# A change to a kernel

A Trainium2 kernel in Tile. Each change is traced through the code before it is run; then its result is given, and at the end why.

## The inputs

From the reference program:

~~~python
D_MODEL = 1024
BATCH = 1
SEQ = 512
DEPTH = 2
N_MIXERS = 2
N_SSD_LAYERS = (DEPTH + N_MIXERS - 1) // N_MIXERS
N_LRU_LAYERS = DEPTH // N_MIXERS
SSD_EXPAND = 2
SSD_D_INNER = SSD_EXPAND * D_MODEL
SSD_HEADDIM = 64
SSD_HEADS = SSD_D_INNER // SSD_HEADDIM
SSD_GROUPS = 4
SSD_HPG = SSD_HEADS // SSD_GROUPS
SSD_D_STATE = 128
SSD_CONV = 4
SSD_CHUNK = 128
SSD_CONV_DIM = SSD_D_INNER + 2 * SSD_GROUPS * SSD_D_STATE
SSD_IN_DIM = SSD_D_INNER + SSD_CONV_DIM + SSD_HEADS
LRU_WIDTH = 1280
LRU_HEADS = 10
LRU_BLOCK = LRU_WIDTH // LRU_HEADS
LRU_CONV = 4
LRU_C = 8.0
D_FF = 4 * D_MODEL
FFN_CONV = 3
EPS = 1e-6
N_EVEN = (DEPTH + 1) // 2
N_ODD = DEPTH // 2
HGRN_DIM = D_MODEL // 2
HGRN_HEAD_DIM = 128
HGRN_HEADS = HGRN_DIM // HGRN_HEAD_DIM
HGRN_CHUNK = 64
S5_DIM = D_MODEL - HGRN_DIM
S5_GROUP = 16
S5_GROUPS = S5_DIM // S5_GROUP
S5_STATE = 64
S5_DT_MIN = 1e-3
S5_DT_MAX = 1e-1
EVEN_IN = 4 * HGRN_DIM + S5_DIM
MLA_HEADS = 8
MLA_Q_RANK = 384
MLA_KV_RANK = 256
def setup_inputs(seed=0):
    out = dict(first_inputs(seed))
    for name, value in second_inputs(seed + 1).items():
        if name != "x":
            out[name + "_2"] = value
    return out
def setup_inputs(seed=0):
    import zlib
    import numpy as np
    out = dict(_drawn_inputs(seed))
    spreads = {}
    factors = {'ssd_conv_b': 3.292,
     'lru_b_gx': 8.0,
     'lru_b_ga': 8.0,
     'lru_b_out': 3.267,
     'ffn_conv_b': 3.815,
     'norm_mix_g_2': 6.161,
     'norm_ffn_g_2': 5.36,
     'final_norm_g_2': 8.309,
     'hgrn_lb_logits_2': 3.295,
     'hgrn_norm_g_2': 8.0,
     's5_a_re_2': 64.0,
     's5_a_im_2': 64.0,
     's5_log_dt_2': 64.0,
     's5_b_re_2': 64.0,
     's5_b_im_2': 64.0,
     's5_c_re_2': 64.0,
     's5_c_im_2': 64.0,
     's5_b_glu_2': 46.584,
     'mla_q_norm_g_2': 8.0,
     'mla_kv_norm_g_2': 8.0,
     'ffn_conv_b_2': 7.817}
    for name, (base, spread) in spreads.items():
        noise = np.random.default_rng([zlib.crc32(name.encode()), seed]).standard_normal(out[name].shape)
        drawn = base * np.exp(spread * noise) if base else spread * noise
        out[name] = __import__('jax').numpy.asarray(drawn.astype(out[name].dtype))
    for name, factor in factors.items():
        out[name] = (out[name] * factor).astype(out[name].dtype)
    return out
~~~

## The kernel

This version passes the check below. Parts that the changes do not touch are left out, as marked.

~~~python
import numpy as np
import concourse.bass as bass
import concourse.tile as tile
from concourse import mybir
from concourse.masks import make_identity
F32 = mybir.dt.float32
F32R = mybir.dt.float32r
I32 = mybir.dt.int32
AF = mybir.ActivationFunctionType
ALU = mybir.AluOpType
AX = mybir.AxisListType
PSUM = bass.MemoryType.PSUM
DRAM = bass.MemoryType.DRAM
P = 128
T = 512
# ... lines 16 to 34 left out
def _up(w, js):
    kt = w.shape[0] // P
# ... lines 37 to 53 left out
        self.at, self.parts, self.n = {}, [], 0
    def add(self, name, a):
        self.at[name] = (self.n, a.shape[1])
        self.parts.append(a)
        self.n += a.shape[1]
def layout(i):
# ... lines 60 to 88 left out
    v.add("s5d", _cols(i["s5_d_2"][0]))
    v.add("s5bg", _cols(i["s5_b_glu_2"][0]))
# ... lines 91 to 108 left out
def weights(i, used):
# ... lines 110 to 119 left out
    lin = _up(w, list(range(10, 20)) + list(range(10)))
# ... lines 121 to 130 left out
    parts.update(ein=_chunks(w, kj, 8), glu=_down(i["s5_w_glu_2"][0], _groups(4)),
# ... lines 132 to 146 left out
    for l in range(2):
        for st, nf, wu, wd in ((l, FF1, "ffn_w_up", "ffn_w_down"), (2 + l, FF2, "ffn_w_in_2", "ffn_w_out_2")):
# ... lines 149 to 151 left out
            parts.update({f"up{st}": _up(i[wu][l], js), f"down{st}": _down(i[wd][l], G_FF[nf])})
# ... lines 153 to 155 left out
class Pool:
    def __init__(self, pool, allocs):
        self.pool, self.allocs = pool, allocs
    def tile(self, shape, dt, name, tag=None, bufs=None):
        kw = {k: v for k, v in (("tag", tag), ("bufs", bufs)) if v is not None}
        t = self.pool.tile(shape, dt, name=name, **kw)
        if tag is not None:
            self.allocs.setdefault((id(self), tag), []).append(t.tensor.name)
        return t
class Chunk:
    def __init__(self, halves):
        self.halves = halves
    def blk(self, n):
# ... lines 169 to 171 left out
class Weights:
# ... lines 173 to 176 left out
    def load(self):
# ... lines 178 to 186 left out
    def _half(self):
        c, h = self.c, self.done
        i = h // 2
        if h % 4 == 0 and h:
            self.load()
# ... lines 192 to 195 left out
        if e[0] == "a":
            c.nc.scalar.copy(hi, r)
# ... lines 198 to 200 left out
        self.halves.append((hi, lo))
        self.done += 1
    def ahead(self, n):
        while self.done < min(n, 2 * self.n):
            self._half()
    def next(self, name):
        i = len(self.used)
        self.used.append((name, self.count.get(name, 0)))
        self.count[name] = self.count.get(name, 0) + 1
        self.ahead(2 * i + 2 + self.look)
        return Chunk(self.halves[2 * i:2 * i + 2])
class Flow:
    def __init__(self):
        self.t, self.q, self.n = 0.0, [], 0
    def spawn(self, gen, prio, delay=0.0, cond=None):
        self.q.append([prio, self.n, gen, self.t + delay, cond])
        self.n += 1
    def run(self):
        while self.q:
            ok = [e for e in self.q if e[4] is None or e[4]()]
# ... lines 221 to 225 left out
            try:
                r = next(e[2])
# ... lines 228 to 233 left out
def build(tc, nc, aps, at, stages):
# ... lines 235 to 238 left out
    with ExitStack() as st:
        def pool(name, bufs=1, space=None, **kw):
            if space is not None:
                kw["space"] = space
            return Pool(st.enter_context(tc.tile_pool(name=name, bufs=bufs, **kw)), c.allocs)
# ... lines 244 to 251 left out
        V, A, G, PE = nc.vector, nc.scalar, nc.gpsimd, nc.tensor
        W = Weights(c, aps["w"])
# ... lines 254 to 257 left out
        for k in range(KD):
            (nc.scalar if k < 3 else nc.sync).dma_start(x[k], aps["xT"][:, k])
            if k == 2:
                W.load()
        nc.sync.dma_start(vec[:, 16:], aps["vec"][:, 16:])
        def vc(name, j=0, n=1):
            o, m = at[name]
            assert j + n <= m
            return vec[:, o + j:o + j + n]
# ... lines 267 to 275 left out
        FULL = slice(0, T)
        def tmp(name, w=T, dt=F32):
            return wk.tile([P, w], dt, name=name, tag="t")
        def mmps(tag="mm"):
            if tag == "mm":
                return mmpool.tile([P, T], F32, name=tag, tag=tag)
            return c.ps.tile([P, T], F32, name=tag, tag=tag, bufs=c.psb[tag])
        def tt(o, a, b, op=ALU.mult, eng=None):
            (eng or V).tensor_tensor(o, a, b, op=op)
# ... lines 285 to 291 left out
        def proj(ps, ch, xs, k0=0):
            n = len(xs)
            for k in range(n):
                mm3(ps, ch.blk(k0 + k), xs[k], k == 0, k == n - 1)
        def split_to(hi, lo, src):
            A.copy(hi, src)
            V.tensor_tensor(lo, src, hi.bitcast(F32), op=ALU.subtract)
            return hi, lo
        def split(pl, src, name, bufs=1):
# ... lines 301 to 312 left out
        def log_exp():
            tc.keep_in_program_order(A.preload_act_table_set("natural_log_exp_and_others"))
        def inv_rms(r, s, n, sl=FULL, eps=None, load=True):
            if load:
                log_exp()
            ps = mmps("ax")
            PE.matmul(ps[:, sl], lhsT=ones, rhs=s[:, sl], start=True, stop=True)
            A.activation(r[:, sl], ps[:, sl], AF.Ln, scale=1.0 / n, bias=epsb if eps is None else eps)
            A.activation(r[:, sl], r[:, sl], AF.Exp, scale=-0.5)
        def new_s():
            return rpool.tile([P, T], F32, name="S", tag="S")
        def new_r():
            return rpool.tile([P, T], F32, name="R", tag="R")
        def rstd(tiles, n, eps=None, eng=None, r=None):
            s, r = new_s(), new_r() if r is None else r
            for k, t in enumerate(tiles):
                add_square(s, t, k, eng=eng)
            inv_rms(r, s, n, eps=eps)
            return r
        class Entry:
            def __init__(self, gain):
                self.gain, self.xs, self.s, self.r = gain, [None] * KD, new_s(), None
                self.squared = False
            def put(self, k, sl=FULL, square=True):
                gk = vc(self.gain, k)
                if self.xs[k] is None:
                    self.xs[k] = (main.tile([P, T], F32R, name=f"xh{k}", tag=f"xh{k}"),
                                  main.tile([P, T], F32R, name=f"xl{k}", tag=f"xl{k}"))
                hi, lo = self.xs[k]
                A.activation(hi[:, sl], x[k][:, sl], AF.Identity, scale=gk)
# ... lines 343 to 347 left out
            def norm(self, load=True):
                if self.r is None:
                    if not self.squared:
                        for k in range(KD):
                            add_square(self.s, x[k], k, eng=G)
                    self.r = new_r()
                    inv_rms(self.r, self.s, KD * P, load=load)
                return self.r
        def down(name, hs, acc, first=None):
            n = len(hs)
            per = 8 // n
            for j in range(KD):
                if j % per == 0:
                    ch = W.next(name)
                ps = mmps(c.dn)
                proj(ps, ch, hs, k0=(j % per) * n)
                if first is None:
# ... lines 365 to 368 left out
        def copy_first(a, ps, j):
            A.copy(a, ps)
        def drain(gen):
            for _ in gen:
                pass
        def post_end(name, hs, acc, gpost, nxt, units, xo=None):
            n = len(hs)
            per = 8 // n
            W.look = 0
            log_exp()
            c.dn = "dn" if "dn" in c.psb else "ax"
            chs = [W.next(name) for _ in range(n)]
            s, r = new_s(), new_r()
            def dn(j, h):
                sl = HALF[h]
                ps = mmps(c.dn)
                for k in range(n):
                    mm3(ps[:, sl], chs[j // per].blk((j % per) * n + k), cut(hs[k], sl), k == 0, k == n - 1)
                tt(acc[j][:, sl], ps[:, sl], acc[j][:, sl], ALU.add)
                add_square(s, acc[j], j, sl)
            def newx(k, h):
# ... lines 390 to 392 left out
                V.scalar_tensor_tensor(x[k][:, sl], t[:, sl], vc(gpost, k), (xo or x)[k][:, sl],
# ... lines 394 to 399 left out
            inv_rms(r, s, KD * P, HALF[0], load=False)
# ... lines 401 to 404 left out
            uc = [W.next(u) for u in units]
            up = [mmps() for _ in units]
            for k in range(KD):
                for u, ps in zip(uc, up):
                    mm3(ps[:, HALF[0]], u.blk(k), cut(nxt.xs[k], HALF[0]), k == 0, k == KD - 1)
                if k == 1:
                    inv_rms(r, s, KD * P, HALF[1], load=False)
            for k in range(KD):
                newx(k, 1)
            for u, ps in zip(uc, up):
                for k in range(KD):
                    mm3(ps[:, HALF[1]], u.blk(k), cut(nxt.xs[k], HALF[1]), k == 0, k == KD - 1)
            W.look = 2
            return up
        def res_end(name, hs, nxt):
            n = len(hs)
            per = 8 // n
            for j in range(KD):
                if j % per == 0:
                    ch = W.next(name)
                ps = mmps(c.dn)
                proj(ps, ch, hs, k0=(j % per) * n)
# ... lines 427 to 429 left out
        def final_end(name, hs):
            n = len(hs)
            per = 8 // n
            W.look = 0
            log_exp()
            c.dn = "dn" if "dn" in c.psb else "ax"
            chs = [W.next(name) for _ in range(n)]
            s, r = new_s(), new_r()
            def dn(j, h):
                sl = HALF[h]
                ps = mmps(c.dn)
                for k in range(n):
                    mm3(ps[:, sl], chs[j // per].blk((j % per) * n + k), cut(hs[k], sl), k == 0, k == n - 1)
                tt(x[j][:, sl], ps[:, sl], x[j][:, sl], ALU.add)
                add_square(s, x[j], j, sl)
            def outs(h):
                sl = HALF[h]
                for k in range(0, KD, 2):
                    o = tmp("o").rearrange("p (j t) -> p j t", j=2)
                    for j in range(2):
                        V.scalar_tensor_tensor(o[:, j], x[k + j][:, sl], vc("final", k + j), r[:, sl],
# ... lines 451 to 456 left out
            inv_rms(r, s, KD * P, HALF[0], load=False)
# ... lines 458 to 460 left out
            inv_rms(r, s, KD * P, HALF[1], load=False)
            outs(1)
        def conv(name, src, nt, w, b):
            o = tmp(name)
            A.activation(o, src[:, nt - 1:], AF.Identity, scale=w[nt - 1], bias=b)
# ... lines 466 to 472 left out
        def softplus(out, v, w, sign=1.0):
            u = tmp("spu", w)
            V.scalar_tensor_tensor(u, v, -1.0, v, op0=ALU.mult, op1=ALU.max)
            A.activation(u, u, AF.Exp, scale=-1.0)
# ... lines 477 to 488 left out
        def token_major(pl, r):
            pt = mmps("ax")
            for q in range(4):
                PE.transpose(pt[:, q * 32:q * 32 + 32], r[:32, q * P:q * P + P], ident[:32, :32])
            rt = pl.tile([P, 4], F32, name="rt")
            V.tensor_copy(rt, pt[:, :P].rearrange("p (q e) -> p q e", e=32)[:, :, 0])
            return rt
        def ssd(pl, ent, pre, fin):
            NT = 24
            acc = x
            xs = ent.xs
# ... lines 500 to 509 left out
            V.tensor_scalar(cwh, vc("scw", 0, 5 * NT), 0.5, None, op0=ALU.mult)
            def sm(name, dt=F32, w=P):
                return pl.tile([P, w], dt, name=name)
            dt, da, dtdec, etot = sm("dt"), sm("da"), sm("dtdec"), sm("etot")
            dah, dal = sm("dah", F32R), sm("dal", F32R)
# ... lines 515 to 520 left out
            def dts(dtT):
                pt = mmps("ax")
# ... lines 523 to 525 left out
                tt(v.rearrange("p (q h) -> p q h", q=4), pt[:, :P].rearrange("p (q h) -> p q h", q=4),
                   vc("dtb", 0, 32).unsqueeze(1).to_broadcast([P, 4, 32]), ALU.add)
                softplus(dt, v, P)
                ea = tmp("ea", 32)
                A.activation(ea, vc("alog", 0, 32), AF.Exp)
# ... lines 531 to 536 left out
                pd = mmps("ax")
# ... lines 538 to 543 left out
                pc = mmps("ax")
# ... lines 545 to 549 left out
                A.copy(ecsh, ecs[:32])
# ... lines 551 to 556 left out
            def conv_silu(pad, ch, name, bufs):
# ... lines 558 to 560 left out
                A.activation(th, o, AF.Tanh)
# ... lines 562 to 566 left out
            def bcs(g, B, C, out):
                pb = mmps("ax")
# ... lines 569 to 571 left out
                A.copy(Bt, pb)
                pcb = mmps("ax")
# ... lines 574 to 585 left out
            def core(g, qd, bc, xc, zs, gated):
# ... lines 587 to 589 left out
                for q2 in range(2):
                    px = mmps("ax")
# ... lines 592 to 602 left out
                def seg(q):
                    h0 = q * 32 + 8 * g + 4 * qd
                    pg = mmps("ax")
# ... lines 606 to 618 left out
                ent_ = pl.tile([P, 3, 256], F32, name="ent", tag="ent", bufs=2)
                for q in range(3):
                    if q % 2 == 0:
                        pst = mmps("ax")
# ... lines 623 to 625 left out
                    if q == 0:
                        A.copy(ent_[:, 0], d)
# ... lines 628 to 633 left out
                sc.append(seg(1))
                yield 0.5, 1.0
                py = [mmps("y") for _ in range(2)]
                for q in range(4):
# ... lines 638 to 641 left out
                    if q < 2:
                        sc.append(seg(q + 2))
                    yield 1.4, 0.5
                for jj in range(2):
                    j = 2 * qd + jj
                    ch = 4 * g + j
                    po = mmps("ax")
# ... lines 649 to 651 left out
                    pe = mmps("ax")
# ... lines 653 to 655 left out
                    A.copy(be[:, P:], pe[:, P:])
                    tt(be[:, P:], po[:, P:], be[:, P:])
                    y = tmp("yy")
                    V.scalar_tensor_tensor(y, xc[jj], vc("sd", ch), py[jj], op0=ALU.mult, op1=ALU.add)
# ... lines 660 to 664 left out
                    gated.append(zs[jj])
# ... lines 666 to 671 left out
                inv_rms(rg, sums[g], 4 * P, eps=eps4)
                yield 0.9, 4.0, lambda: st_.downs >= g
                hs = []
                for j in range(4):
                    n = tmp("yn")
                    V.scalar_tensor_tensor(n, gated[j], vc("snorm", 4 * g + j), rg, op0=ALU.mult, op1=ALU.mult)
                    hs.append(split(pl, n, "hs", bufs=4))
# ... lines 679 to 689 left out
            def unit(tag="mm"):
                ps = mmps(tag)
                proj(ps, W.next("sin"), xs)
                return ps
            def dense():
                pd = unit()
                pre = [unit(), unit()]
                R[0] = ent.norm()
                pre += [unit("y"), unit("y")]
# ... lines 699 to 702 left out
                pre = [pad_in(ps) for ps in pre]
                def one():
                    if pre:
                        return pre.pop(0), 0.0
# ... lines 707 to 709 left out
                for g in range(4):
# ... lines 711 to 718 left out
                    for qd in range(2):
# ... lines 720 to 722 left out
                        for j in range(2):
                            ps, d = one()
                            xc.append(conv_silu(ps, 4 * g + 2 * qd + j, "xc", 5))
                            yield d, 0.0
                        for j in range(2):
# ... lines 728 to 731 left out
                            A.activation(th, z, AF.Tanh, scale=0.5)
                            zt = pl.tile([P, T], F32, name="zs", tag="zs", bufs=7)
                            V.scalar_tensor_tensor(zt, th, 1.0, z, op0=ALU.add, op1=ALU.mult)
                            zs.append(zt)
# ... lines 736 to 740 left out
            for k in range(KD):
                t = pl.tile([P, T], F32, name="xo", tag="zs" if k < 7 else "xc", bufs=7 if k < 7 else 5)
                nc.scalar.dma_start(t, kept[:, k])
                xo.append(t)
            return fin("sout", st_.hs, acc, "norm_mix_post0", xo)
        def lru(pl, ent, pre, fin):
            acc = [pl.tile([P, T], F32, name=f"acc{j}") for j in range(KD)]
            NH = 10
            xs = ent.xs
            flow = Flow()
            pre = list(pre)
            def more(n):
                for _ in range(n):
                    ps = mmps("ax")
                    proj(ps, W.next("lin"), xs)
                    pre.append(ps)
            more(1)
            r = ent.norm()
            more(2)
            psp, nsp = pl.tile([P, NH], F32, name="psp"), pl.tile([P, NH], F32, name="nsp")
            softplus(psp, vc("lam", 0, NH), NH, sign=-1.0)
# ... lines 762 to 764 left out
            V.tensor_scalar(lneg.rearrange("p (h t) -> p h t", t=3),
                            vc("lbin", 10, NH).unsqueeze(2).to_broadcast([P, NH, 3]), -1.0, None, op0=ALU.mult)
            tt(lcb, vc("lcw", 0, NH), vc("lcw", NH, NH), ALU.add)
            for t_ in (2, 3):
                tt(lcb, lcb, vc("lcw", NH * t_, NH), ALU.add)
            tt(lcb, lcb, vc("lbin", 10, NH))
            tt(lcb, lcb, vc("lcb", 0, NH), ALU.add)
            hb = pl.tile([P, 2 * NH], F32, name="hb")
            V.tensor_scalar(hb, vc("lbg", 0, 2 * NH), 0.5, None, op0=ALU.mult)
            hseq, held, done = {}, [None], [0]
            def unit():
                if pre:
                    return pre.pop(0)
                ps = mmps()
                proj(ps, W.next("lin"), xs)
                return ps
            def gates(pair, xb, xbs):
                hold = []
                for h in pair:
                    if h % 4 == 0:
                        held[0] = W.next("lg")
                    for n in range(2):
                        ps = mmps("ax")
                        mm3(ps, held[0].blk(2 * (h % 4) + n), xbs[h], True, True)
                        gt = tmp("gt")
                        A.activation(gt, ps, AF.Tanh, scale=0.5, bias=hb[:, NH * n + h:NH * n + h + 1])
                        hold.append(gt)
                gx, ga = hold[0::2], hold[1::2]
                ths, ats = [], []
                for n, h in enumerate(pair):
                    th = tmp("th")
                    A.activation(th, ga[n], AF.Tanh, scale=psp[:, h:h + 1], bias=psp[:, h:h + 1])
                    V.scalar_tensor_tensor(gx[n], gx[n], 1.0, xb[h], op0=ALU.add, op1=ALU.mult)
                    ths.append(th)
                for n, h in enumerate(pair):
                    a_ = tmp("at")
                    A.activation(a_, ga[n], AF.Exp, scale=nsp[:, h:h + 1], bias=nsp[:, h:h + 1])
                    ats.append(a_)
                for n, h in enumerate(pair):
                    A.activation(ths[n], ths[n], AF.Sqrt, scale=0.25)
# ... lines 805 to 811 left out
            def dense():
                for p in range(0, NH, 2):
                    xb, xbs = {}, {}
                    yield 0.0, 0.0, lambda: done[0] >= p // 2 - 1
                    for h in (p, p + 1):
# ... lines 817 to 820 left out
                        o = conv("co", pad, 4, [vc("lcw", NH * t_ + h) for t_ in range(4)], lcb[:, h:h + 1])
# ... lines 822 to 825 left out
                for q, grp in enumerate((range(4), range(4, 8), range(8, 10))):
                    hs = []
                    for h in grp:
# ... lines 829 to 831 left out
                        A.activation(t, t, AF.Gelu_apprx_tanh, bias=vc("lbin", h))
                        yield 5.2, 0.0, lambda: h in hseq
                        tt(t, t, hseq[h])
                        hs.append(split(pl, t, "hs", bufs=7))
                    if prev is not None:
# ... lines 837 to 839 left out
            def bias_first(a, ps, j):
                A.activation(a, ps, AF.Identity, bias=vc("lbout", j))
# ... lines 842 to 846 left out
        def parts_2pi():
            left, out = TWOPI, []
            for _ in range(3):
                e = np.floor(np.log2(left)) - 7
                p = np.floor(left / 2.0 ** e) * 2.0 ** e
                out.append(float(p))
                left -= p
            return out + [float(left)]
        def sincos(sin, cos, ang, k):
# ... lines 856 to 862 left out
            A.activation(k, ang, AF.Sin, scale=0.5)
            tt(k, k, k)
            V.tensor_scalar(cos, k, -2.0, 1.0, op0=ALU.mult, op1=ALU.add)
        NG = 32
        s5t = dram.tile([4, P, 3584], F32, name="s5t")
        kpad = dram.tile([NG, 16, 240], F32, name="kpad")
        def s5_tables(pl):
            def sm(name, w=NG):
                return pl.tile([P, w], F32, name=name)
            sa = sm("sa", 3 * NG)
            nc.scalar.dma_start(sa, aps["s5a"])
            ar, ai, ld = sa[:, :NG], sa[:, NG:2 * NG], sa[:, 2 * NG:]
            sgn, nsgn = sm("sgn", 1), sm("nsgn", 1)
# ... lines 876 to 883 left out
            dt, mag, rho8 = sm("dt5"), sm("mag"), sm("rho8")
            A.activation(dt, ld, AF.Exp)
            t0, t1 = sm("t0"), sm("t1")
            tt(t0, ar, dt)
            A.activation(mag, t0, AF.Exp)
            A.activation(rho8, t0, AF.Exp, scale=8.0)
            tt(t0, ai, dt)
            si, co = sm("si"), sm("co")
            sincos(si, co, t0, t1)
            yield
            pwr, pwi = sm("pwr", 9 * NG), sm("pwi", 9 * NG)
            rvr, rvi = sm("rvr", 8 * NG), sm("rvi", 8 * NG)
# ... lines 896 to 911 left out
            den, xr = sm("den"), sm("xr")
# ... lines 913 to 918 left out
            cre, cim = sm("cre"), sm("cim")
# ... lines 920 to 933 left out
            uc, us = sm("uc", 6 * NG), sm("us", 6 * NG)
            c0, s0 = co, si
            for n in range(8):
                if n < 2:
                    cn, sn = sm(f"c_{n}"), sm(f"s_{n}")
# ... lines 939 to 953 left out
            for m in range(4):
# ... lines 955 to 983 left out
                H, W_ = big("HD", 1152), big("W_", 1152)
                tt(r4(H, 8), pw4(rvr, 8), f4(bb, 8), eng=G)
# ... lines 986 to 991 stand in the diff
                        PE.transpose(pt[:, e * P:e * P + P], H[:, (4 * hf + e) * P:(4 * hf + e) * P + P], ident)
                    el = tmp("el")
                    A.copy(el, pt)
# ... lines 995 to 997 left out
                tt(r4(D, 9), pw4(pwr, 9), f4(C, 9), eng=G)
                tt(r4(W_, 9), pw4(pwi, 9), f4(C2, 9), eng=G)
# ... lines 1000 to 1005 stand in the diff
                    a_, q_ = 32 * (g % 4), (g // 4) * P
                    PE.matmul(pk[a_:a_ + 32, q_:q_ + P], lhsT=bbp[:, g], rhs=D3[:, g, :P], start=True, stop=True)
                ks = tmp("ks", 256)
                A.copy(ks, pk[:, :256])
# ... lines 1010 to 1027 left out
                for n, t in enumerate((tc_, ts_, rho)):
                    nc.scalar.dma_start(s5t[m][:, 2048 + n * T:2048 + n * T + T], t)
                yield
# ... lines 1031 to 1038 stand in the diff
            V.tensor_copy(swap[:, 64:], ident[:, :64])
            lb, lb1 = sm("lb", 4), sm("lb1", 4)
            m0, e0, e1 = sm("m0", 4), sm("e0", 4), sm("e1", 4)
            tt(m0, vc("hlb0", 0, 4), vc("hlb1", 0, 4), ALU.max)
            tt(e0, vc("hlb0", 0, 4), m0, ALU.subtract)
            A.activation(e0, e0, AF.Exp)
            tt(e1, vc("hlb1", 0, 4), m0, ALU.subtract)
            A.activation(e1, e1, AF.Exp)
# ... lines 1047 to 1057 stand in the diff
            live, ready, ph = [0], [False], [0, 0, 0]
            def v3(a):
                return a.rearrange("p (g h) -> p g h", g=8)
            def unit():
                if pre:
                    return pre.pop(0)
                ps = mmps()
                proj(ps, W.next("ein"), xs)
                return ps
            vt = [pl.tile([P, T], F32, name=f"v{q}") for q in range(4)]
            def dense():
                for m in range(4):
                    ps = unit()
                    uj = tmp("uj")
# ... lines 1072 to 1080 stand in the diff
                        k = 2 * kk + k2
                        wh, wl = ch.halves[k2]
                        for q in range(4):
                            xh, xl = cut(xs[k], slice(q * P, q * P + P))
                            PE.matmul(pv[q], lhsT=xh, rhs=wh, start=k == 0, stop=False)
                            PE.matmul(pv[q], lhsT=xl, rhs=wh, start=False, stop=False)
# ... lines 1087 to 1092 stand in the diff
                for h in range(4):
                    yield 0.0, 0.0, lambda: live[0] < 2
                    live[0] += 1
                    t = []
                    for n in range(3):
# ... lines 1098 to 1100 left out
                        t.append(p)
                        if n == 0:
                            gate(h, p)
                        yield 5.2, 0.0
                    flow.spawn(head(h, *t), 0, 3.0)
# ... lines 1106 to 1115 stand in the diff
                b3 = b.rearrange("p (n t) -> p n t", t=64)
                kc = tmp("kc")
                tt(kc.rearrange("p (n t) -> p n t", t=64), b3[:, :, 63:64].to_broadcast([P, 8, 64]), b3, ALU.subtract)
                eb = f
                A.activation(eb, b, AF.Exp)
                kd = pl.tile([P, T], F32, name="kd", tag="kd", bufs=2)
                A.activation(kd, b, AF.Exp, scale=-1.0)
                A.activation(kc, kc, AF.Exp)
                tt(kd, kd, key)
                tt(kc, kc, key)
                keys[h] = (eb, kd, kc)
            def head(h, f, q, g):
# ... lines 1128 to 1135 stand in the diff
                kt = tmp("kt")
                A.copy(kt, pt)
                pa = mmps("ax")
# ... lines 1139 to 1141 left out
                at_ = pl.tile([P, T], F32, name="att", tag="att", bufs=1)
                A.copy(at_, pa)
                a3 = at_.rearrange("p (n t) -> p n t", t=P)
# ... lines 1145 to 1165 stand in the diff
                    PE.matmul(po[:, s], lhsT=vt[blk][:, h * P:h * P + P], rhs=at_[:, s], start=True, stop=False)
                    for n in (2 * blk, 2 * blk + 1):
                        if n:
                            s = slice(n * 64, n * 64 + 64)
                            PE.matmul(po[:, s], lhsT=st[:, n - 1], rhs=q[:, s], start=False, stop=n % 2 == 1)
                o = tmp("o")
# ... lines 1172 to 1181 stand in the diff
                if h == 1:
                    flow.spawn(down("eout", hs[:2], x), 6, 4.0, lambda: sent[0] == 4)
                yield 0.9, 0.0
            def s5(m):
                yield 0.0, 0.0, lambda: ph[0] >= m
# ... lines 1187 to 1192 left out
                yield 0.0, 0.0, lambda: ph[1] >= m
# ... lines 1194 to 1197 left out
                pX = mmps("ax")
                for g in range(8):
                    PE.matmul(pX[:, g * 64:g * 64 + 64], lhsT=W1[:, g * P:g * P + P], rhs=up[:, g],
                              start=True, stop=True)
# ... lines 1202 to 1208 stand in the diff
                Tm = pl.tile([P, 8, P], F32, name="Tm", tag="Tm", bufs=1)
                for j in range(8):
                    nc.sync.dma_start(Tm[j * 16:j * 16 + 16],
                                        kpad[8 * m:8 * m + 8, :, 112 - 16 * j:240 - 16 * j].rearrange("g h n -> h g n"))
                def swapped(a):
                    p = mmps("ax")
# ... lines 1215 to 1218 left out
                tt(X2, p, ts_)
                tt(X, X, tc_, eng=G)
# ... lines 1221 to 1227 stand in the diff
                tt(Sc, Sc, tc_, eng=G)
                St = tmp("St")
                S3 = v3(St)
# ... lines 1231 to 1237 stand in the diff
                    PE.matmul(d, lhsT=Tm[:, g], rhs=up[:, g], start=True, stop=False)
                    PE.matmul(d, lhsT=D3[:, g], rhs=S3[:, g], start=False, stop=True)
                y_ = tmp("ys")
                A.copy(y_, pY)
                ph[2] = m + 1
# ... lines 1243 to 1245 left out
                yield 3.5, 4.0
                yj = tmp("yj")
# ... lines 1248 to 1261 stand in the diff
                        ch = W.next("glu")
# ... lines 1263 to 1270 stand in the diff
                    yield from down("eout", ys, x)
                    sent[0] = 4
# ... lines 1273 to 1276 left out
        def mla(pl, ent, pre, fin):
            SC = 192 ** -0.5
            xs = ent.xs
# ... lines 1280 to 1303 left out
            def unit():
                ps = mmps()
                proj(ps, W.next("oin"), xs)
                if r[0] is None:
                    r[0] = ent.norm()
                return ps
            def down_in(g, n, out):
                for k in range(n):
# ... lines 1312 to 1314 left out
                    out.append(t)
            def lat_norm(g, out):
                n = len(out)
                rr = rstd(out, n * P, r=keep("r" + g))
                sp = []
                for k, t in enumerate(out):
                    gk = vc(g, k)
                    hi, lo = keep(f"{g}h{k}", dt=F32R), keep(f"{g}l{k}", dt=F32R)
                    A.activation(hi, t, AF.Identity, scale=gk)
                    V.scalar_tensor_tensor(lo, t, gk, hi.bitcast(F32), op0=ALU.mult, op1=ALU.subtract)
                    sp.append((hi, lo))
                return sp, rr
            def rotary(t, o):
                p = mmps("ax")
# ... lines 1329 to 1333 left out
            vt = [keep(f"v{q}", 1024) for q in range(4)]
            kr = keep("krr")
            hs, live, done = [None] * 8, [0], [0]
            def latent_out(state, name, sp, rr, tag, bufs):
                if state[0] is None or state[2] == state[1]:
                    state[0], state[2] = W.next(name), 0
                ps = mmps()
                proj(ps, state[0], sp, k0=state[2] * len(sp))
                state[2] += 1
                o = keep(tag, tag=tag, bufs=bufs)
                tt(o, ps, rr)
                return o
            def dense():
                lkv, lq = [], []
                for k in range(2):
# ... lines 1349 to 1351 left out
                    lkv.append(t)
                    yield 5.2, 0.0
                for k in range(3):
# ... lines 1355 to 1357 left out
                    lq.append(t)
# ... lines 1359 to 1366 left out
                rt = token_major(pl, rkv)
                ch = [W.next("ukv"), W.next("ukv")]
                for hf in range(2):
                    for q in range(4):
# ... lines 1371 to 1377 left out
                        A.activation(vt[q][:, hf * T:hf * T + T], ps, AF.Identity, scale=rt[:, q:q + 1])
# ... lines 1379 to 1397 left out
            def attend(h, qn, qr, kn):
                e = 64 * (h % 2)
                po = []
                def scores(i):
                    n = (i + 1) * P
                    b = slice(i * P, n)
                    ps = mmps("ax")
# ... lines 1405 to 1411 left out
                    A.activation(p[:, :n], ps[:, :n], AF.Exp, scale=SC, bias=mx, accum_out=sm_)
# ... lines 1413 to 1415 left out
                def turn(i, p):
                    n = (i + 1) * P
                    pt = mmps("ax")
                    for j in range(i + 1):
                        PE.transpose(pt[:, j * P:j * P + P], p[:, j * P:j * P + P], ident)
                    A.copy(p[:, :n], pt[:, :n])
                def values(i, p):
                    if not po:
                        po.append(mmps("ax"))
                    for j in range(i + 1):
                        PE.matmul(po[0][:, i * P:i * P + P], lhsT=vt[j][:, h * P:h * P + P],
# ... lines 1427 to 1440 left out
                A.copy(o, po)
# ... lines 1442 to 1452 left out
        def ffn(pl, ent, pre, fin, n, side=None):
# ... lines 1454 to 1461 left out
            xs, pre = ent.xs, list(pre)
            def convd(ps, ch, nm):
                pad = padded("p" + nm, 3)
                tt(pad[:, 2:], ps, r)
                return conv("c" + nm, pad, 3, [vc(cw, t * nch + ch) for t in range(3)], vc(cb, ch))
            def unit(tag="mm"):
                ps = mmps(tag)
                proj(ps, W.next(f"up{n}"), xs)
                return ps
            while len(pre) < 3:
                pre.append(unit())
            pre.append(unit("dn"))
            r = ent.norm()
            pre += [unit("dn"), unit("dn")]
            def up(b):
                pa, pb = pre.pop(0) if pre else unit(), pre.pop(0) if pre else unit()
                a = convd(pa, b, "a")
                act = tmp("act")
                if block == 1:
                    u = convd(pb, FF1 + b, "b")
                    A.activation(act, a, AF.Gelu_apprx_tanh)
# ... lines 1483 to 1488 left out
            prev = None
            for q, grp in enumerate(G_FF[nb]):
# ... lines 1491 to 1499 stand in the diff
            if side is not None:
                drain(side)
# ... lines 1502 to 1504 left out
        GAIN = {"ssd": "norm_mix_pre0", "ffn0": "norm_ffn_pre0", "lru": "norm_mix_pre1", "ffn1": "norm_ffn_pre1",
                "even": "norm_mix_g_20", "ffn2": "norm_ffn_g_20", "mla": "norm_mix_g_21", "ffn3": "norm_ffn_g_21"}
        UNITS = {"ffn2": ["up2"] * 3, "ffn0": ["up0"] * 3, "lru": ["lin"] * 3, "ffn1": ["up1"] * 3, "even": ["ein"] * 3}
        BANKS = {"ssd": dict(ax=3, y=2), "lru": dict(ax=5), "even": dict(ax=5), "mla": dict(ax=5)}
        PLAN = {"lru": ("vg",)}
        ent, pre = Entry(GAIN[stages[0]]), []
        for k in range(KD):
            ent.put(k, square=False)
        for n, s in enumerate(stages):
            nxt = Entry(GAIN[stages[n + 1]]) if n + 1 < len(stages) else None
            def fin(name, hs, acc=None, gpost=None, xo=None):
                if acc is not None:
                    return post_end(name, hs, acc, gpost, nxt, UNITS[stages[n + 1]], xo)
                if nxt is not None:
                    return res_end(name, hs, nxt)
                return final_end(name, hs)
            W.plan = PLAN.get(s, ("av",))
            c.psb = BANKS.get(s, dict(ax=2, dn=3))
            c.dn = "dn" if "dn" in c.psb else "mm"
            with tc.tile_pool(name=s, bufs=1, reuse_waits="tile") as sb, \
                    tc.tile_pool(name=s + "ps", bufs=1, space=PSUM, reuse_waits="tile") as ps:
                pl, c.ps = Pool(sb, c.allocs), Pool(ps, c.allocs)
                keep.append((pl, c.ps))
                if s.startswith("ffn"):
                    side = s5_tables(pl) if s == "ffn1" else None
                    pre = ffn(pl, ent, pre, fin, int(s[3]), side)
                else:
                    pre = {"ssd": ssd, "lru": lru, "even": even, "mla": mla}[s](pl, ent, pre, fin)
            ent = nxt
    return W.used
def in_order(tc, nc, allocs):
# ... lines 1536 to 1540 left out
    for names in allocs.values():
        w = [first[n] for n in names if n in first]
        for a, b in zip(w[:-1], w[1:]):
# ... lines 1544 to 1546 left out
def kernel(**inputs):
# ... lines 1548 to 1550 left out
    arrays, at = layout(inputs)
    nc = bacc.Bacc("TRN2", target_bir_lowering=False, num_devices=1)
    aps = {n: nc.dram_tensor(n, a.shape, mybir.dt.from_np(a.dtype), kind="ExternalInput").ap()
           for n, a in arrays.items()}
    aps["w"] = nc.dram_tensor("w", (N_CHUNKS, P, 1024), F32, kind="ExternalInput").ap()
    aps["out"] = nc.dram_tensor("out", (P, KD, T), F32, kind="ExternalOutput").ap()
# ... lines 1557 to 1562 left out
~~~

## The check

Each version is built for the chip and then run in the instruction-level simulator with its race detector on. The run must end, and the outputs must be finite and agree with the reference within bounds. A version can fail by a data race, a semaphore race, a deadlock, NaN or inf, wrong values, a read of memory that it has not written, or a refusal by the build. The simulator fills memory that was never written with NaN and refuses most reads of bytes that still belong to an earlier tile. Tile gives a tile its slot at its first write; tiles of one tag take their slots in the order in which the code first writes them, while other ready work may be reordered; a deadlock over slots is found when the kernel is built. The race detector takes semaphore waits and drains, with what follows from them, as order. Queue order serves between TensorE's matmuls and transposes, except in the row-tile case below; on another engine it does not order a compute instruction's write after an earlier compute instruction's read, whatever the distance. It also counts as data races, when nothing orders them, two engines on one PSUM bank and 32-partition quadrant, reads included; two matmuls from different row tiles of one tiling mode into one bank and quadrant; and two Pool instructions in which different Q7 cores both read or both write the same 16 partitions, the cores being counted from each operand's start partition. A wait on an engine's compute instruction covers its earlier compute instructions. Most reads of SBUF or PSUM bytes last written under another tensor's name are refused, padding included.

## Change 1, to the kernel above

~~~diff
--- before.py
+++ after.py
@@ -986,6 +986,8 @@
                 tt(r4(W_, 8), pw4(rvi, 8), f4(bb2, 8), eng=G)
                 tt(H[:, :1024], H[:, :1024], W_[:, :1024], ALU.add, eng=G)
                 yield
+                yield
+                yield
                 for hf in range(2):
                     pt = mmps("ax")
                     for e in range(4):
@@ -1000,6 +1002,8 @@
                 tt(D, D, W_, ALU.subtract, eng=G)
                 D3 = v3(D)
                 nc.scalar.dma_start(s5t[m][:, 1024:2048].rearrange("p (g n) -> p g n", g=8), D3[:, :, 16:])
+                yield
+                yield
                 yield
                 pk = mmps("ax")
                 for g in range(8):
@@ -1031,8 +1035,12 @@
         def even(pl, ent, pre, fin):
             def sm(name, w):
                 return pl.tile([P, w], F32, name=name)
-            pre = list(pre)
-            xs, r = ent.xs, ent.norm()
+            pre, xs = list(pre), ent.xs
+            while len(pre) < 4:
+                ps = mmps("mm" if len(pre) < 3 else "ax")
+                proj(ps, W.next("ein"), xs)
+                pre.append(ps)
+            r = ent.norm()
             flow = Flow()
             swap = sm("swap", P)
             V.tensor_copy(swap[:, :64], ident[:, 64:])
@@ -1047,11 +1055,14 @@
             tt(e1, e0, e1, ALU.add)
             V.reciprocal(e1, e1)
             tt(lb, e0, e1)
-            V.tensor_scalar(lb1, lb, -1.0, 1.0, op0=ALU.mult, op1=ALU.add)
+            V.tensor_scalar(lb1, lb, -0.5, 0.5, op0=ALU.mult, op1=ALU.add)
+            V.tensor_scalar(lb, lb, 0.5, 0.5, op0=ALU.mult, op1=ALU.add)
+            hng, sbg = sm("hng", 4), sm("sbg", 4)
+            V.tensor_scalar(hng, vc("hng", 0, 4), 0.5, None, op0=ALU.mult)
+            V.tensor_scalar(sbg, vc("s5bg", 0, 4), 0.5, None, op0=ALU.mult)
             cmask = sm("cmask", T)
             G.memset(cmask, 1.0)
             G.memset(cmask.rearrange("p (n t) -> p n t", t=64)[:, :, 0], 0.0)
-            rt = token_major(pl, r)
             ud = dram.tile([4 * P, 8, 64], F32, name="ud")
             yd = dram.tile([4 * P, 8, 64], F32, name="yd")
             hs, z, ys, sent = [None] * 4, [None] * 4, [None] * 4, [0]
@@ -1072,9 +1083,9 @@
                     tt(uj.rearrange("p (j c) -> p j c", j=8), ps.rearrange("p (c j) -> p j c", j=8),
                        r.rearrange("p (c j) -> p j c", j=8))
                     nc.sync.dma_start(ud[m * P:(m + 1) * P], uj.rearrange("p (j c) -> p j c", j=8))
-                    yield 5.2, 0.0
+                    yield 0.0 if m < 3 else 20.8, 0.0
                     flow.spawn(s5(m), 1, 8.0)
-                pv = [mmps("ax") for _ in range(4)]
+                pv = [mmps("mm" if q < 3 else "ax") for q in range(4)]
                 for kk in range(4):
                     ch = W.next("ein")
                     for k2 in range(2):
@@ -1087,6 +1098,7 @@
                             PE.matmul(pv[q], lhsT=xh, rhs=wl, start=False, stop=k == KD - 1)
                     if kk < 3:
                         yield 5.2, 0.0
+                rt = token_major(pl, r)
                 for q in range(4):
                     A.activation(vt[q], pv[q], AF.Identity, scale=rt[:, q:q + 1])
                 yield 5.2, 0.0
@@ -1106,10 +1118,11 @@
                 ready[0] = True
             keys = {}
             def gate(h, f):
-                A.activation(f, f, AF.Sigmoid)
+                A.activation(f, f, AF.Tanh, scale=0.5)
                 V.tensor_scalar(f, f, lb1[:, h:h + 1], lb[:, h:h + 1], op0=ALU.mult, op1=ALU.add)
                 key = tmp("key")
                 G.tensor_scalar(key, f, -1.0, 1.0, op0=ALU.mult, op1=ALU.add)
+                log_exp()
                 A.activation(f, f, AF.Ln)
                 b = tmp("b")
                 V.tensor_tensor_scan(b, cmask, f, initial=0.0, op0=ALU.mult, op1=ALU.add)
@@ -1128,8 +1141,8 @@
                 eb, kd, kc = keys[h]
                 tt(q, q, eb)
                 sg = tmp("sg")
-                A.activation(sg, g, AF.Sigmoid)
-                tt(g, g, sg)
+                A.activation(sg, g, AF.Tanh, scale=0.5)
+                V.scalar_tensor_tensor(g, sg, 1.0, g, op0=ALU.add, op1=ALU.mult)
                 pt = mmps("ax")
                 for n in range(4):
                     PE.transpose(pt[:, n * P:n * P + P], kc[:, n * P:n * P + P], ident)
@@ -1145,21 +1158,23 @@
                 G.affine_select(a3, a3, pattern=[[0, 4], [1, P]], base=0, channel_multiplier=-1,
                                 compare_op=ALU.is_ge, fill=0.0)
                 G.memset(a3[:64, :, 64:], 0.0)
-                yield 1.5, 1.0
+                yield 1.5, 3.0
                 st = pl.tile([P, 7, P], F32, name="st", tag="st", bufs=2)
-                for n in range(7):
-                    if n % 4 == 0:
-                        pds = mmps("ax")
-                    o, blk = 64 * (n % 2), n // 2
-                    d = pds[:, (n % 4) * P:(n % 4) * P + P]
-                    PE.matmul(d, lhsT=kt[o:o + 64, blk * P:blk * P + P], rhs=vt[blk][o:o + 64, h * P:h * P + P],
-                              start=True, stop=True)
-                    if n == 0:
-                        A.copy(st[:, n], d)
-                    else:
-                        V.scalar_tensor_tensor(st[:, n], st[:, n - 1], eb[:, 64 * n + 63:64 * n + 64], d,
-                                               op0=ALU.mult, op1=ALU.add)
-                yield 1.5, 4.0
+                for n0 in (0, 4):
+                    pds = mmps("ax")
+                    ns = range(n0, min(n0 + 4, 7))
+                    ds = [pds[:, (n % 4) * P:(n % 4) * P + P] for n in ns]
+                    for n, d in zip(ns, ds):
+                        o, blk = 64 * (n % 2), n // 2
+                        PE.matmul(d, lhsT=kt[o:o + 64, blk * P:blk * P + P],
+                                  rhs=vt[blk][o:o + 64, h * P:h * P + P], start=True, stop=True)
+                    for n, d in zip(ns, ds):
+                        if n == 0:
+                            A.copy(st[:, n], d)
+                        else:
+                            V.scalar_tensor_tensor(st[:, n], st[:, n - 1], eb[:, 64 * n + 63:64 * n + 64], d,
+                                                   op0=ALU.mult, op1=ALU.add)
+                yield 1.5, 5.0
                 po = mmps("ax")
                 for blk in range(4):
                     s = slice(blk * P, blk * P + P)
@@ -1172,10 +1187,10 @@
                 A.copy(o, po)
                 s = tmp("so")
                 add_square(s, o, 0)
-                yield 2.4, 1.5
+                yield 2.4, 4.0
                 rr = tmp("ro")
-                inv_rms(rr, s, P)
-                V.scalar_tensor_tensor(o, o, vc("hng", h), rr, op0=ALU.mult, op1=ALU.mult)
+                inv_rms(rr, s, P, load=False)
+                V.scalar_tensor_tensor(o, o, hng[:, h:h + 1], rr, op0=ALU.mult, op1=ALU.mult)
                 tt(o, o, g)
                 hs[h] = split(pl, o, "hs", bufs=4)
                 live[0] -= 1
@@ -1202,7 +1217,7 @@
                 X = tmp("X")
                 A.copy(X, pX)
                 ph[0] = m + 1
-                yield 1.8, 1.2, lambda: ph[2] >= m
+                yield 1.8, 2.0, lambda: ph[2] >= m
                 D = pl.tile([P, 1024], F32, name="sD", tag="sD", bufs=1)
                 nc.sync.dma_start(D, s5t[m][:, 1024:2048])
                 D3 = v3(D)
@@ -1221,7 +1236,7 @@
                 tt(X, X, X2, ALU.subtract)
                 Sc = tmp("Sc")
                 V.tensor_tensor_scan(Sc, rho, X, initial=0.0, op0=ALU.mult, op1=ALU.add)
-                yield 0.9, 4.0
+                yield 0.9, 7.0
                 p = swapped(Sc)
                 S2 = tmp("S2")
                 tt(S2, p, ts_)
@@ -1231,7 +1246,7 @@
                 G.memset(S3[:, :, 0], 0.0)
                 tt(S3[:, :, 1:], v3(Sc)[:, :, :63], v3(S2)[:, :, :63], ALU.add)
                 ph[1] = m + 1
-                yield 0.9, 3.0
+                yield 0.9, 4.0
                 pY = mmps("ax")
                 for g in range(8):
                     d = pY[:, g * 64:g * 64 + 64]
@@ -1248,14 +1263,14 @@
                 nc.sync.dma_start(yj.rearrange("p (j c) -> p j c", j=8), yd[m * P:(m + 1) * P])
                 uj = tmp("uj")
                 nc.sync.dma_start(uj.rearrange("p (j c) -> p j c", j=8), ud[m * P:(m + 1) * P])
-                V.scalar_tensor_tensor(yj, uj, vc("s5d", m), yj, op0=ALU.mult, op1=ALU.add)
-                zt = pl.tile([P, T], F32, name=f"z{m}")
-                A.activation(zt.rearrange("p (c j) -> p j c", j=8), yj.rearrange("p (j c) -> p j c", j=8),
-                             AF.Gelu_apprx_tanh)
-                z[m] = zt
+                z[m] = pl.tile([P, T], F32, name=f"z{m}")
+                V.scalar_tensor_tensor(z[m].rearrange("p (c j) -> p j c", j=8), uj.rearrange("p (j c) -> p j c", j=8),
+                                       vc("s5d", m), yj.rearrange("p (j c) -> p j c", j=8), op0=ALU.mult, op1=ALU.add)
                 if all(t is not None for t in z):
                     flow.spawn(glu(), 4, 5.0, lambda: ready[0])
             def glu():
+                for m in range(4):
+                    A.activation(z[m], z[m], AF.Gelu_apprx_tanh)
                 zs = [split_in(z[k], k) for k in range(4)]
                 for j in range(4):
                     if j % 2 == 0:
@@ -1263,8 +1278,9 @@
                     ps = mmps()
                     proj(ps, ch, zs, k0=4 * (j % 2))
                     sg = tmp("sg")
-                    A.activation(sg, ps, AF.Sigmoid, bias=vc("s5bg", j))
-                    tt(sg, sg, z[j])
+                    A.activation(sg, ps, AF.Tanh, scale=0.5, bias=sbg[:, j:j + 1])
+                    V.scalar_tensor_tensor(sg, sg, 1.0, z[j], op0=ALU.add, op1=ALU.mult)
+                    V.tensor_scalar(sg, sg, 0.5, None, op0=ALU.mult)
                     ys[j] = split_in(sg, 4 + j)
                     yield 2.6, 0.0
                 def dn():
@@ -1491,9 +1507,8 @@
                 hs = []
                 for b in grp:
                     hs.append(up(b))
-                    for _ in range(2):
-                        if side is not None:
-                            next(side, None)
+                    for _ in range(3 if side is not None else 0):
+                        next(side, None)
                 if prev is not None:
                     drain(down(f"down{n}", prev, acc, copy_first if block == 1 and q == 1 else None))
                 prev = hs
~~~

### Trace

1. The hunks in order.
- `s5_tables`, two hunks: two extra `yield` each; no buffer touched.
- `even` head: `pre` is filled to four units before `ent.norm()`, the fourth in PSUM tag "ax".
- `lb1`, `lb` rescaled; new tiles `hng`, `sbg` [128, 4]; `token_major` removed here.
- `dense`: yield times; `pv` takes three "mm" slots and one "ax"; `token_major` placed after the `pv` matmuls.
- `gate`: Tanh for Sigmoid, `log_exp()` added.
- `head`: Tanh form of the gate; the state loop split into matmuls first, reads after, on `pds` (tag "ax", one bank); `load=False`; `hng` as gain.
- `s5`: yield times; `z[m]` written by VectorE; Gelu moved to `glu`.
- `glu`: Tanh form with `sbg`.
- `ffn`: three `next(side, None)` per block instead of two.

2. Yields in `s5_tables`. Each m gains four yields, and the caller advances three steps per block. `drain(side)` after the loop emits whatever is left, and `next(side, None)` tolerates exhaustion. The new yields stand before `pt = mmps("ax")` and `pk = mmps("ax")`, so no PSUM tile of the printed lines is held across them. Only emission order moves.

3. The `pre` loop. `UNITS["even"]` is `["ein"] * 3`, so `pre` arrives with three entries when `post_end` precedes, and the loop runs once with `len(pre) == 3`, tag "ax". Is the weight order kept? `unit()` pops `pre` for m = 0..3, so the fourth `W.next("ein")` is the same chunk that `unit()` fetched for m = 3 before. Slots: "even" has `ax=5`; the fourth unit holds one, `inv_rms` inside `ent.norm()` takes a second. The held one is released by the `tt` into `uj` at m = 3, which needs only `r`. No cycle.

4. The arithmetic of the gate. Sigmoid(x) = 0.5 + 0.5·tanh(x/2). The old value is lb + (1 − lb)·sigmoid = (0.5 + 0.5·lb) + (0.5 − 0.5·lb)·tanh. The new `lb1 = -0.5*lb + 0.5` is written before `lb = 0.5*lb + 0.5` overwrites `lb`; both are on VectorE, a write after a read that Tile's tile history tracks. With lb = 0.4: `lb1` = 0.3, `lb` = 0.7; tanh = −1 gives 0.4, tanh = 1 gives 1.0. `Ln` sees at least the old lb, which is positive. The forms agree.

5. The output gate. `(sg + 1) * g` is twice silu(g); `hng = 0.5 * vc("hng", 0, 4)` halves it, and `hng` is written in `even` before any `head`. In `glu`, tanh(0.5·ps + 0.5·b) with `sbg = 0.5 * s5bg`, then `(sg + 1) * z[j]`, then × 0.5, equals sigmoid(ps + b)·z. The `vc` assert needs 4 columns; the old code indexed both names at 0..3.

6. Table loads. `load=False` drops a preload only. The Trainium skill, "ScalarE: Activation LUTs", states that a compiler pass places a load before every activation that needs one, and `gate` now calls `log_exp()` itself. How the builder treats `preload_act_table_set` is left out; no fault follows from the printed lines.

7. `pv` and `token_major`. `pv[0..2]` need three "mm" slots; 5 "ax" banks out of 8 leave at most three for "mm", and three units already arrive in `pre`. Those three are read by the `tt` into `uj` for m = 0..2, emitted earlier. `token_major` takes one "ax" while `pv[3]` holds another; three remain for `s5`. `rt` is written by `V.tensor_copy` directly before its first printed read `scale=rt[:, q:q + 1]`. Other readers of `rt` in the omitted lines cannot be seen. Each `pv[q]` is its own tile, so its `start=k == 0` clears only its own bank.

8. `z[m]`. The scalar_tensor_tensor writes all 512 columns through the "p (c j) -> p j c" view; both inputs are SBUF from partition 0. `z[m]` is assigned and written with no yield between, so `all(t is not None ...)` still follows the writes. `glu` applies Gelu in place to all four before `split_in`. Same values, later.

9. The state loop, run by hand. `pds` is [128, 512] fp32, 2 KiB per partition, one bank. For n0 = 0:
- n = 0: o = 0, blk = 0, `kt[0:64]`, columns 0..127.
- n = 1: o = 64, blk = 0, `kt[64:128]`, columns 128..255.
- n = 2: o = 0, blk = 1, columns 256..383.
- n = 3: o = 64, blk = 1, columns 384..511.
For n0 = 4: n = 4 (o = 0), 5 (o = 64), 6 (o = 0), columns 0..383 of a second tile. Each matmul contracts over 64 partitions and has M = 128, so it writes all four quadrants. Operands starting at partition 0 and at 64 are row tiles (0, 0) and (64, 0) of one tiling mode.

10. Values in that loop. Each matmul has `start=True, stop=True` on its own columns; a later start clears bits and leaves data, and nothing accumulates. The chain `st[:, n-1]` to `st[:, n]` keeps its order, n = 4 reading `st[:, 3]`. The sums are unchanged.

11. What ordered matmul n and matmul n+1 before the change? The old loop emitted matmul 0, `A.copy(st[:, 0], d)`, matmul 1, the VectorE read, matmul 2, and so on. Tile serializes any two engines on one bank of a tensor, so the copy waited on matmul 0 and matmul 1 waited on the copy. Every pair of neighbouring matmuls was thus joined by a semaphore chain through a reader, which implied completion of the earlier write.

12. What orders them now? `for n, d in zip(ns, ds): PE.matmul(...)` emits four matmuls with no reader between; all reads come in the second loop. Matmuls 0 and 1 write disjoint columns, and two TensorE instructions get queue order only from Tile. Their semaphore waits are on `kt` (ScalarE copy), `vt[blk]` (ScalarE activation) and the release of the slot's earlier tile, none of which follows matmul 0 of this tile. The Trainium skill, "PSUM — Partial Sum Buffer", states that different row tiles may not access one bank at the same time, that software must synchronise them, and that such writes into one bank and quadrant raise the collision. The check counts this as a data race and does not accept queue order across row tiles. Matmul 0 (rows 0..63) and matmul 1 (rows 64..127) into `pds` are unordered, on every schedule, first at head 0.

13. The reads of that loop. `A.copy(st[:, 0], d)` on ScalarE and the VectorE read for n = 1 share the bank, but the latter reads `st[:, 0]` and so waits on the copy. The VectorE instruction has one PSUM input. This pair is closed.

14. Remaining risks. The changed yield times reorder emission among `s5`, `head` and `dense`, which shifts the use of "ax" and "t" slots; the size of the "t" pool is left out, so a slot deadlock at build cannot be excluded by count. SBUF growth is two tiles of 16 bytes per partition before padding.

15. Weighing. The arithmetic, moved reads and PSUM slot counts close. A build deadlock from reordering would be met earlier but is only possible and rests on unseen lines. The row-tile pair in `pds` is certain: the reorder removed the reader that chained the matmuls. The version is expected to build and then fail with a data race, a PSUM bank conflict between matmuls n = 0 and n = 1 in `head(0)`.

Verdict before the run: it fails with a data race (chance of passing: 4 in 100).

### Result

The version failed with a data race.

~~~text
PsumBankConflict: PSUM bank conflict (core 0): PE WRITE(ax_16238) and the earlier PE WRITE(ax_16238) both use PSUM bank 4, partitions 0-31, and nothing orders them: the earlier instruction is PE instruction #8080 and engine PE is only synchronized with PE instructions through #8055. PSUM collision: two Tensor Engine matmuls from different row tiles (stationary operands at SBUF partitions 0 and 64, tiling mode 64x128) write the same PSUM bank quadrant (partitions 0-127 and 0-127) without ordering. The PE array runs different row tiles of one tiling mode concurrently; on trn2 this is NRT error 1004 (PSUM_COLLISION) at 4 or more fp32 columns per matmul and silently wrong sums at 1-2 columns.
Prior Instruction I-16239 :  PE Matmult wait:S[Activation_49]>=1347 out=[dt.float32@ax_16238_set:[[512, 128], [1, 128]]] in=[dt.float32@v0_15695_set:[[512, 64], [1, 128]], dt.float32@kt_16181_set:[[512, 64], [1, 128]]] start_tensor_calc=True stop_tensor_calc=True tile_size=(64, 128) tile_position=(0, 0) 
Current Instruction I-16240 :  PE Matmult out=[dt.float32@ax_16238_set+128:[[512, 128], [1, 128]]] in=[dt.float32@v0_15695_set+32768:[[512, 64], [1, 128]], dt.float32@kt_16181_set+32768:[[512, 64], [1, 128]]] start_tensor_calc=True stop_tensor_calc=True tile_size=(64, 128) tile_position=(64, 0) 
~~~

## Trying a fix

Step 12 found this fault. I-16239 is its matmul n = 0, stationary `kt` at partition 0, and I-16240 is n = 1, stationary at partition 64; both write `ax_16238` in bank 4, with PE synchronized only through #8055, before #8080. Giving each row tile its own bank keeps the batching.

~~~diff
--- before.py
+++ after.py
@@ -1161,18 +1161,16 @@
                 yield 1.5, 3.0
                 st = pl.tile([P, 7, P], F32, name="st", tag="st", bufs=2)
-                for n0 in (0, 4):
-                    pds = mmps("ax")
-                    ns = range(n0, min(n0 + 4, 7))
-                    ds = [pds[:, (n % 4) * P:(n % 4) * P + P] for n in ns]
-                    for n, d in zip(ns, ds):
-                        o, blk = 64 * (n % 2), n // 2
-                        PE.matmul(d, lhsT=kt[o:o + 64, blk * P:blk * P + P],
-                                  rhs=vt[blk][o:o + 64, h * P:h * P + P], start=True, stop=True)
-                    for n, d in zip(ns, ds):
-                        if n == 0:
-                            A.copy(st[:, n], d)
-                        else:
-                            V.scalar_tensor_tensor(st[:, n], st[:, n - 1], eb[:, 64 * n + 63:64 * n + 64], d,
-                                                   op0=ALU.mult, op1=ALU.add)
+                pds = [mmps("ax") for _ in range(2)]
+                ds = [pds[n % 2][:, (n // 2) * P:(n // 2) * P + P] for n in range(7)]
+                for n, d in enumerate(ds):
+                    o, blk = 64 * (n % 2), n // 2
+                    PE.matmul(d, lhsT=kt[o:o + 64, blk * P:blk * P + P],
+                              rhs=vt[blk][o:o + 64, h * P:h * P + P], start=True, stop=True)
+                for n, d in enumerate(ds):
+                    if n == 0:
+                        A.copy(st[:, n], d)
+                    else:
+                        V.scalar_tensor_tensor(st[:, n], st[:, n - 1], eb[:, 64 * n + 63:64 * n + 64], d,
+                                               op0=ALU.mult, op1=ALU.add)
                 yield 1.5, 5.0
                 po = mmps("ax")
~~~

Even n write columns 0 to 511 of one tile from row tile 0; odd n write columns 0 to 383 of another from row tile 64. Live tiles never share a bank, so no mixed pair remains. The count stays two "ax" tiles per head, now held together, against five slots with at most one printed long holder, `pre[3]` or `pv[3]`. All reads follow in the old chain. A later fault hidden by this early stop remains the main risk. Chance of passing: 87 in 100.

The patched version passed the check.

The pass confirms that two tiles split by row tile close the conflict and that "ax" suffices; nothing was run on a chip, and no hunk was tested alone. It cures the fault. Given up is an overlap: the n = 0 read now waits for n = 2, 4 and 6. The forecast's "two "ax" tiles per head" is false: that is the state loop's count, and `head` also takes `pa` and `po`. No other printed place needs mending.

## Why change 1 failed

The rule that decides is the one in the Trainium skill, "PSUM — Partial Sum Buffer": matmuls from different row tiles may not access one bank at once, and software must order them. Before the change the ScalarE or VectorE read between two matmuls of one `pds` tile supplied that order. A chip would be harmed too: the page reports error 1004 for this pairing at four or more fp32 columns, and these matmuls write 128.

The trace in hindsight. The trace's forecast was right, by the real cause. Step 12 decided it, on the table of step 9 and the lost reader chain of step 11. Step 11 says too much with "Every pair of neighbouring matmuls": in the old loop n = 4 took a new `pds` tile, so no read of the first tile had to join n = 3 to n = 4; the argument for n = 0 and n = 1 stands. Step 14's doubt of a slot deadlock at build is settled, since the failing version built and ran to this conflict. The patched version keeps every other hunk, and its pass bears out in the simulator, within the check's bounds, the arithmetic of steps 4, 5 and 8. Steps 7 and 14 rested on left-out lines (other readers of `rt`, the size of the "t" pool).

To carry over. When a change moves PSUM reads out from between matmuls that share a tile, list each matmul's operand start partition and output bank. Matmuls from different row tiles of one tiling mode may not write one bank and quadrant without a wait or an explicit drain between them (here, separate PSUM tiles give them separate banks).
